# A change to a kernel

A Trainium2 kernel in raw Bass. Each change is traced through the code before it is run; then its result is given, and at the end why.

## The inputs

From the reference program:

~~~python
D_MODEL = 1024
BATCH = 1
SEQ = 256
DEPTH = 1
DEC_BATCH = 8
DEC_SEQ = 1
PAST_LEN = 2048
PAGE_SIZE = 128
N_MEM = 256
CHUNK = 128
A_GROUPS = 4
A_GROUP_DIM = 128
A_WIDTH = A_GROUPS * A_GROUP_DIM
B_PAIRS = ((128, 1), (512, 4), (2048, 16))
B_HEADS_PER_GROUP = 4
B_HEADS = B_HEADS_PER_GROUP * len(B_PAIRS)
B_HEAD_DIM = 64
B_WIDTH = B_HEADS * B_HEAD_DIM
B_OUT = B_HEADS_PER_GROUP * B_HEAD_DIM
BAND_BLOCK = 128
C_HEADS = 4
C_HEAD_DIM = 128
C_WIDTH = C_HEADS * C_HEAD_DIM
N_BRANCH = 3
REL_BUCKETS = 32
REL_MAX_DIST = 2048
N_EXPERTS = 32
TOP_K = 4
D_FF = D_MODEL
SWIGLU_LIMIT = 7.0
SWIGLU_ALPHA = 1.702
MOE_BLOCK = 128
EPS = 1e-6
NEG_INF = -1e30
IN_SPLITS = (B_WIDTH, 2 * B_WIDTH, 3 * B_WIDTH, 3 * B_WIDTH + A_WIDTH, 3 * B_WIDTH + 2 * A_WIDTH, 3 * B_WIDTH + 2 * A_WIDTH + C_WIDTH)
IN_WIDTH = 3 * B_WIDTH + 2 * A_WIDTH + C_WIDTH + N_BRANCH * D_MODEL
kernel_name = 'hybrid_gmlp_dilated_moe_step'
~~~

The reference program's inputs, by name, type and shape:

~~~text
x_prompt: float32 [1, 256, 1024]
x_sample: float32 [8, 1, 1024]
cache_win0_kv: float32 [1, 8, 128, 2, 4, 64]
cache_win1_kv: float32 [1, 8, 512, 2, 4, 64]
cache_win2_kv: float32 [1, 8, 2048, 2, 4, 64]
cache_mem_kv: float32 [1, 8, 256, 2, 4, 128]
mem_prompt: float32 [1, 256, 1024]
rel_bias: float32 [32, 12]
norm_mix: float32 [1, 1024]
norm_mem: float32 [1, 1024]
w_in: float32 [1, 1024, 6912]
ln_v_g: float32 [1, 512]
ln_v_b: float32 [1, 512]
w_spatial: float32 [1, 4, 128, 128]
b_spatial: float32 [1, 4, 128]
w_mem_kv: float32 [1, 1024, 1024]
w_branch_a: float32 [1, 512, 1024]
w_branch_b: float32 [1, 256, 1024]
w_branch_c: float32 [1, 512, 1024]
w_out: float32 [1, 1024, 1024]
norm_ffn: float32 [1, 1024]
w_router: float32 [1, 1024, 32]
b_router: float32 [1, 32]
w_gate_up: float32 [1, 32, 1024, 2048]
b_gate_up: float32 [1, 32, 2048]
w_down: float32 [1, 32, 1024, 1024]
b_down: float32 [1, 32, 1024]
norm_final: float32 [1024]
~~~

## The kernel

This version passes the check below. Parts that the changes do not touch are left out, as marked.

~~~python
import math
from contextlib import ExitStack
import concourse.bass as bass
import numpy as np
from concourse import mybir
F32 = mybir.dt.float32
BF16 = mybir.dt.bfloat16
I32 = mybir.dt.int32
U32 = mybir.dt.uint32
ALU = mybir.AluOpType
ACT = mybir.ActivationFunctionType
AX = mybir.AxisListType
P = 128
D = 1024
KD = D // P
SEQ = 256
NS = 8
NT = SEQ + NS
TILES = ((0, 128), (128, 128), (256, NS))
PAIRS = ((128, 1), (512, 4), (2048, 16))
NG = len(PAIRS)
HPG = 4
NH = NG * HPG
HD = 64
BW = NH * HD
REL_BUCKETS = 32
REL_MAX_DIST = 2048
AG = 4
NM = 256
CH = 4
CD = 128
E = 32
TOPK = 4
EPS = 1e-6
NEG = -1e30
LIMIT = 7.0
ALPHA = 1.702
C_SCALE = 1.0 / math.sqrt(CD)
B_SCALE = 1.0 / math.sqrt(HD)
SLOTS = 64
PASSES = -(-NT // SLOTS)
CHUNKS = KD + KD // 2
ROUND = 2
HALF = NS // 2
VALUE_ROUNDS = {7: 0, 11: 1, 15: 2, 17: 3}
USED = CHUNKS - 2
PAIRED = KD // 2
PARTS = 3
HANK = 384
QO, KO, VO, UO, ZO, CO, GO = 0, BW, 2 * BW, 3 * BW, 3 * BW + 512, 3 * BW + 1024, 3 * BW + 1536
def t5_bucket(dist):
    dist = np.maximum(np.asarray(dist), 0)
    exact = REL_BUCKETS // 2
    ratio = np.log(np.maximum(dist, exact) / exact) / math.log(REL_MAX_DIST / exact)
    large = np.minimum(exact + (ratio * (REL_BUCKETS - exact)).astype(np.int32), REL_BUCKETS - 1)
    return np.where(dist < exact, dist, large).astype(np.int32)
# ... lines 57 to 79 left out
    def cols(w, a, b):
        return w[0, :, a:b].rearrange("(k p) c -> p k c", p=P)
    def whole(w, p):
        return w[0].rearrange("(k p) c -> p k c", p=p)
# ... lines 84 to 92 left out
def schedule():
    s = [("vec",)] + [("memT", k) for k in range(KD)] + [("xn",)] + [("kc", h) for h in range(CH)] + [("xT", k) for k in range(KD)]
    s += [("vc", t) for t in range(2)] + [("kct", t) for t in range(2)]
    s += [("q", m) for m in range(6)] + [("rel", g) for g in range(NG)] + [("sbias",), ("wsp",)] + [("k", m) for m in range(6)]
    s += [("v", t, 0) for t in range(3)] + [("v", t, 1) for t in range(3)]
    s += [("kt", t, n) for t in range(3) for n in range(2)] + [("qc", m) for m in range(4)]
    big = [("zv", t) for t in range(3)] + [("zu", m) for m in range(4)]
    s += [("qs", 0), ("qs", 1), ("qcs",), big[0], ("qrest",), ("vts",), ("qlow",), ("selfb",)]
    big = big[1:]
    for b in range(NS):
        if b == 3:
            s += [("norm_v",)]
        s += [("sk", b), ("skc", b)]
        if b < len(big):
            s += [big[b]]
    s += [("vat",), ("sp", 0), ("sp", 1), ("sp", 2), ("sp", 3), ("slog",)]
    units = [("C", h, t) for t in range(2) for h in range(CH)] + [("B", h, t) for t in range(2) for h in range(HPG)]
    for n in range(len(units) + 2):
        if n < len(units):
            s += [("score", n, units[n])]
        if n < 16:
            s += [("p" if n % 2 == 0 else "g", "a", n // 2)]
        if 1 <= n <= len(units):
            s += [("turn", n - 1, units[n - 1])]
        if n >= 2:
            s += [("mix", n - 2, units[n - 2])]
        if n == 2:
            s += [("stop",)]
# ... lines 121 to 131 left out
            s += [("p", br, m), ("g", br, m)]
    s += [("wos", 0), ("wos", 1), ("wo", 0, 0), ("woz", 0), ("wo", 0, 1), ("woz", 1), ("scale", 0), ("hi", 2), ("hi", 0)]
    s += [("wo", 1, 0), ("xt", 2, 0), ("xt", 0, 0), ("rest", 2), ("wo", 1, 1), ("xt", 0, 1), ("xt", 1, 0), ("scale", 1), ("xt", 1, 1)]
    s += [("rest", 0), ("hi", 1), ("lo", 2), ("rt",), ("rest", 1), ("lg",), ("top",), ("lo", 0), ("lo", 1), ("pos",)]
    return s
ROTATING = {"vec", "wsp", "rel", "sbias", "memT", "kc", "xT", "vc", "kct", "q", "k", "v", "kt", "qc", "qs", "qcs", "vts",
            "selfb", "skc", "zv", "zu", "vat", "sp", "p", "g", "ssum", "svb", "svc", "svbt", "svct", "wos", "wo", "woz", "xt", "rt", "lg", "pos"}
LAST_USE = {("kc", 3): 0, ("vc", 1): 1, ("q", 3): 2, ("k", 1): 3, ("k", 5): 4, ("v", 2, 0): 5, ("v", 2, 1): 6, ("qc", 3): 7,
            ("zv", 2): 8, ("zu", 3): 9}
for _n, _br in enumerate("acb"):
    LAST_USE[("g", _br, 3)] = 10 + 3 * _n
    LAST_USE[("p", _br, 7)] = 11 + 3 * _n
    LAST_USE[("g", _br, 7)] = 12 + 3 * _n
LAST_USE[("wo", 1, 0)] = 19
LAST_USE[("wo", 1, 1)] = 20
NORMED = {2: 0, 0: 1, 1: 2}
ROWS_DONE = {("wo", 0, 0): 1, ("woz", 0): 2, ("wo", 0, 1): 3, ("woz", 1): 4, ("wo", 1, 0): 5, ("wo", 1, 1): 6}
def build(nc, I, C, O):
# ... lines 150 to 155 left out
    with ExitStack() as ctx:
        def sb(name, shape, dt=F32):
            return ctx.enter_context(nc.sbuf_tensor(name, shape, dt))
        def sem(name):
            return ctx.enter_context(nc.semaphore(name))
        weights_at = sb("weights", [P, CHUNKS * 2048])
        scratch = weights_at[:, 0:4 * 2048]
        ring = weights_at[:, 4 * 2048:CHUNKS * 2048]
        def block_view(name, p=P):
            n = block_at[name] % 4
            k = blocks[block_at[name]][1].shape[1]
            c = blocks[block_at[name]][1].shape[2]
            return ring[0:p, n * 4096:n * 4096 + k * c].rearrange("p (k c) -> p k c", k=k)
        def chunk_slot(k):
            return k if k < 4 else 4 + (k - 2) % 8
        def chunk_view(k):
            n = chunk_slot(k)
            return weights_at[:, n * 2048:(n + 1) * 2048]
        kv_b = [scratch[:, n * 1792:n * 1792 + 768].rearrange("p (g c) -> p g c", g=NG) for n in range(2)]
        kv_c = [scratch[:, n * 1792 + 768:(n + 1) * 1792].rearrange("p (t c) -> p t c", t=2) for n in range(2)]
        mixed_s = scratch[0:3 * 32 + HPG, 6656:7424]
        probs = [scratch[:, 3584 + n * 768:3584 + (n + 1) * 768] for n in range(2)]
        probs_t = [scratch[:, 5120 + n * 768:5120 + (n + 1) * 768] for n in range(2)]
        mem_tok = scratch[:, 3584:3584 + 2048].rearrange("p (t c) -> p t c", t=2)
        prod = scratch[:, 6656:6656 + 1024]
        q_parts = scratch[0:PARTS * E, 3584:4224].bitcast(BF16)
        q_mid = scratch[0:NS, 4224:4864].bitcast(BF16)
        q_rest = scratch[0:NS, 4864:6144]
        hT = sb("hT", [P, KD, NT])
        acc = hT
        merged = sb("merged", [P, KD, NT])
        memT = merged[:, :, 0:NM]
        x1 = sb("x1", [P, 3, D])
        hank = x1[:, :, :].rearrange("p t c -> p (t c)").rearrange("p (h k) -> p h k", h=NH)
# ... lines 190 to 207 left out
        ident, triu, before, flip, valid = (sq[:, 0:P], sq[:, P:2 * P], sq[:, 2 * P:3 * P], sq[:, 3 * P:4 * P],
                                            sq[:, 4 * P:4 * P + 3])
        ones = sb("ones", [P, P])
        pick_b = sb("pick_b", [PARTS * E, NS], BF16)
# ... lines 212 to 221 left out
        sels = pair[0:REL_BUCKETS, 0:(NG + 1) * P].rearrange("p (g x) -> p g x", g=NG + 1)
        hrow = scratch[0:HPG, 6656:6656 + NG * HANK].rearrange("p (g x) -> p g x", g=NG)
        stat = sb("stat", [P, 40])
        bn = sb("bn", [P, 3, 6])
        bna = sb("bna", [P, 3, 2])
        flat = merged[:, :, :].rearrange("p k t -> p (k t)")
        qs, slf = flat[0:NS, 0:BW + 512], flat[0:NS, BW + 512:2 * BW + 512]
        sbias = sb("sbias", [P, 2 * NH])
        slog = sb("slog", [NS, NH])
        sdiag = sb("sdiag", [NS, NS, NH])
        samp = sb("samp", [P, NS * NH + NS * 2 * CH])
        sB, sC = samp[:, 0:NS * NH], samp[:, NS * NH:]
        smax = sb("smax", [P, NS * NH + NS * 2 * CH])
# ... lines 235 to 264 left out
        lg = small[:, 0:96].rearrange("p (t e) -> p t e", t=3)
# ... lines 266 to 282 left out
        psum = ctx.enter_context(nc.psum_tensor("psum", [P, 8 * 512], F32))
        bank = [psum[:, n * 512:(n + 1) * 512] for n in range(4)]
        wide = [psum[:, (4 + 2 * n) * 512:(6 + 2 * n) * 512] for n in range(2)]
        p_h, p_hT, p_y, p_x = psum[:, 0:1024], psum[:, 1024:2048].rearrange("p (k s) -> p k s", k=KD), wide[0][:, 0:512], wide[0][:, 512:1024]
        p_a = [[psum[:, n * 512:n * 512 + NT] for n in pair_of] for pair_of in ((2, 3), (6, 7))]
        p_gT = wide[1][:, 0:NT]
        square_out = (wide[1], bT_all, wide[0])
        rel_rows = nc.dram_tensor("rel_rows", [NG, HPG, HANK], F32)
        s_sq, s_vecr, s_wsp, s_rel, s_sels, s_lnw, s_bsp, s_w00 = (sem("in_" + n) for n in (
            "square", "vectors", "wsp", "rel", "sample", "lnw", "bsp", "w00"))
        s_router_in, s_gfin_in, s_brow_in, s_grow_in = sem("in_router"), sem("in_gfin"), sem("in_brow"), sem("in_g_ffn_row")
        s_mem_in = [sem(f"in_mem{t}") for t in range(2)]
        s_x_in, s_xagain = sem("in_x"), sem("in_x_again")
        s_block_in = [sem(f"block_in{n}") for n in range(4)]
# ... lines 297 to 299 left out
        s_taken = [sem(f"taken{n}") for n in range(3)]
        s_done = {n: sem("ready_" + n) for n in (
            "ones", "vec", "wspT", "rel_aug", "hrow", "sbias", "xn", "memn", "memT", "xT", "kcT", "kvc", "q", "k", "v", "ktok", "qc",
            "qs", "vts", "sdiag", "selfb", "sk", "va", "vraw", "uT", "aT", "sexp", "sprob", "parmax", "bs", "cs", "th", "merged",
            "masks", "posm", "bexp", "lgs")}
        s_hstore, s_hank, s_kv_in, s_kv_used, s_out = sem("hankel_stored"), sem("in_hankel"), sem("kv_in"), sem("kv_used"), sem("out")
        s_kvin = [sem(f"kv_in{n}") for n in range(2)]
        s_qzero, s_qhi, s_qrest, s_qmid, s_qlow, s_qspread, s_qread = (
            sem("sample_q_" + n) for n in ("zeroed", "high", "rest", "mid", "low", "spread", "read"))
        s_valin = [sem(f"values_in{n}") for n in range(ROUND)]
        s_smix = sem("sample_mix")
        s_kvout, s_kvcout, s_vaout = sem("out_kv"), sem("out_memkv"), sem("out_chunk_v")
        s_copy = sem("out_shift")
        s_score, s_max, s_exp, s_prob, s_turned, s_pt, s_mixed, s_mixout = (sem("att_" + n) for n in (
            "scores", "max", "exp", "probs", "turned", "probs_t", "mixed", "out"))
# ... lines 315 to 326 left out
        s_finj, s_fin, s_finT = sem("final_turned"), sem("final_rows"), sem("final_added")
        def taken(eng, *s):
            eng.wait_ge(s_taken[job[s] % 3], job[s] // 3 + 1)
        block = ctx.enter_context(nc.Block())
        @block.sync
        def _(sp):
# ... lines 333 to 343 left out
            def shift(g, bs):
                w = PAIRS[g][0]
                if w > 512:
                    src = caches[g][0, bs.start, 1:w].rearrange("w a h c -> (w a h c)").rearrange("(e r x) -> e r x", e=16, r=8)
                    dst = O[6 + g][0, bs.start, 0:w - 1].rearrange("w a h c -> (w a h c)").rearrange("(e r x) -> e r x", e=16, r=8)
                else:
                    src = caches[g][0, bs, 1:w].rearrange("b w a h c -> b (w a h c)").rearrange("b (e x) -> e b x", e=16)
                    dst = O[6 + g][0, bs, 0:w - 1].rearrange("b w a h c -> b (w a h c)").rearrange("b (e x) -> e b x", e=16)
                sp.dma_start(dst, src).then_inc(s_copy, 16)
            for n, (name, src) in enumerate(blocks):
                if n >= 4:
                    sp.wait_ge(s_job, last_job[n - 4])
                sp.dma_start(block_view(name, src.shape[0]), src).then_inc(s_block_in[n % 4], 16)
                if 4 <= n and copies:
                    shift(*copies.pop(0))
                if name == "gc1":
                    sp.wait_ge(s_mixed, 2 * (CH + HPG))
                    sp.dma_start(x1[:, 0:2, :], I["x_prompt"][0].rearrange("(t p) c -> p t c", p=P)).then_inc(s_xagain, 16)
                    sp.dma_start(x1[0:NS, 2, :], I["x_sample"][:, 0, :]).then_inc(s_xagain, 16)
                    sp.wait_ge(s_kvcout, 16)
# ... lines 364 to 367 left out
            def chunk(e, k):
                s = chunk_slot(k)
                if k < KD:
                    src = I["w_gate_up"][0, e, k * P:(k + 1) * P, :]
                    dst = chunk_view(k)
                else:
                    r = (k - KD) * 2 * P
                    src = I["w_down"][0, e, r:r + 2 * P, :].rearrange("(p j) c -> p j c", p=P)
                    dst = chunk_view(k).rearrange("p (j c) -> p j c", j=2)
                sp.dma_start(dst, src).then_inc(s_chunk_in[s], 16)
            def chunk_dyn(e, k):
                s = chunk_slot(k)
                if k < KD:
                    src = I["w_gate_up"][0, bass.ds(e, 1), k * P:(k + 1) * P, :].rearrange("e p c -> p (e c)")
                    dst = chunk_view(k)
                else:
                    r = (k - KD) * 2 * P
                    src = I["w_down"][0, bass.ds(e, 1), r:r + 2 * P, :].rearrange("e (p j) c -> p (e j) c", p=P)
                    dst = chunk_view(k).rearrange("p (j c) -> p j c", j=2)
                sp.dma_start(dst, src).then_inc(s_chunk_in[s], 16)
# ... lines 388 to 394 left out
            def one_expert(n33, n32, e):
                for k in range(CHUNKS):
                    if k == CHUNKS - 1:
                        sp.wait_ge(s_y, n33 + 1)
                    elif k == KD - 1:
                        sp.wait_ge(s_gu, n32 * 2)
                    elif k < KD:
                        sp.wait_ge(s_used, n32 * USED + (k + 1 - USED))
                    else:
                        sp.wait_ge(s_used, n32 * USED + (k - USED))
                    chunk_dyn(e, k)
# ... lines 406 to 422 left out
        def _(pool):
# ... lines 424 to 438 left out
            taken(pool, "rel", NG - 1)
            pool.dma_start(rel_rows[:].rearrange("g h x -> h g x"), hrow).then_inc(s_hstore, 16)
            pool.wait_ge(s_hstore, 16)
            src = bass.AP(rel_rows, 0, [[1, P], [HANK, NH], [1, 2 * P]])
            taken(pool, "xT", KD - 1)
            pool.dma_start(hank, src).then_inc(s_hank, 16)
            nc.gpsimd.memset(q_parts, 0.0).then_inc(s_qzero, 1)
            def stream(a, b, rows_b, rows_c, landed):
                for g, (w, dil) in enumerate(PAIRS):
                    src = caches[g][0, b, :, a].rearrange("(j r) h c -> j r (h c)", r=dil)[:, 0, :]
                    pool.dma_start(rows_b[:, g, :], src).then_inc(landed, 16)
                src = I["cache_mem_kv"][0, b, :, a].rearrange("(t p) h c -> p t (h c)", p=P)
                pool.dma_start(rows_c, src).then_inc(landed, 16)
            def keys(b):
                if b >= 2:
                    pool.wait_ge(s_kv_used, b - 1)
                stream(0, b, kv_b[b % 2], kv_c[b % 2], s_kvin[b % 2])
            def values(b):
                if b < ROUND:
                    pool.wait_ge(s_kv_used, NS - 1 + b)
                else:
                    pool.wait_ge(s_job, job[("svc", b // ROUND - 1)] + 1)
                stream(1, b, kv_b[b % ROUND], kv_c[b % ROUND], s_valin[b % ROUND])
            keys(0)
            keys(1)
            taken(pool, "kct", 1)
            dst = O[5][0, 0].rearrange("(t p) a h c -> p t (a h c)", p=P)
            pool.dma_start(dst, kvc).then_inc(s_kvcout, 16)
            taken(pool, "v", 2, 1)
            taken(pool, "kt", 2, 1)
            for a, rows in ((0, k_tok), (1, v_tok)):
                for g, (w, _) in enumerate(PAIRS):
                    c = slice(g * 256, (g + 1) * 256)
                    first = 0 if w >= SEQ else 1
                    dst = O[2 + g][0, 0, :, a].rearrange("(t p) h c -> p t (h c)", p=P)
                    pool.dma_start(dst, rows[:, first:2, c]).then_inc(s_kvout, 16)
                    pool.dma_start(O[6 + g][0, :, w - 1, a].rearrange("b h c -> b (h c)"), rows[0:NS, 2, c]).then_inc(s_kvout, 16)
            for b in range(2, NS):
                keys(b)
            for b in range(ROUND):
                values(b)
            pool.wait_ge(s_done["va"], 1)
            pool.dma_start(O[9][0, :, 0].rearrange("b g c -> b (g c)"), va[0:NS, 2, :]).then_inc(s_vaout, 16)
            pool.wait_ge(s_done["lgs"], 1)
            nc.gpsimd.partition_all_reduce(smax[:], samp[:], P, bass.bass_isa.ReduceOp.max).then_inc(s_done["parmax"], 1)
            for b in range(ROUND, NS):
                values(b)
            pool.wait_ge(s_job, job[("rt",)] + 1)
            nc.gpsimd.memset(y_tok, 0.0).then_inc(s_yzero, 1)
            nc.gpsimd.memset(acc[:], 0.0).then_inc(s_acczero, 1)
# ... lines 489 to 495 left out
        def _(pe):
            def mm(out, lhsT, rhs, start=True, stop=True, **kw):
                return nc.tensor.matmul(out, lhsT, rhs, start=start, stop=stop, **kw)
            def turn(out, in_, n):
                return nc.tensor.transpose(out, in_, ident[0:n, 0:n])
            landed = set()
            def weights(name):
                n = block_at[name]
                if name not in landed:
                    pe.wait_ge(s_block_in[n % 4], 16 * (n // 4 + 1))
                    landed.add(name)
                return block_view(name, blocks[n][1].shape[0])
            def wide_tile(out, w, m, rhs, kn=KD):
                for k in range(kn):
                    last = mm(out, w[:, k, m * P:(m + 1) * P], rhs[:, k, :], k == 0, k == kn - 1)
                return last
            def row_tile(out, lhs, w, t, n):
                t0, tn = TILES[t]
                for k in range(KD):
                    last = mm(out[0:tn, 0:n], lhs[:, k, t0:t0 + tn], w[:, k, 0:n], k == 0, k == KD - 1)
                return last
            pe.wait_ge(s_sq, 16)
            pe.wait_ge(s_done["ones"], 2)
            for s in steps:
# ... lines 520 to 590 left out
                    taken(pe, "v", 2, 1)
                    for i in range(NH // 2):
                        last = turn(o[:, i * NS:(i + 1) * NS], v_tok[0:NS, 2, i * P:(i + 1) * P], NS)
                elif kind == "selfb":
                    pe.wait_ge(s_done["sdiag"], 1)
                    last = mm(o[:, 0:NS * NH], ones[0:NS, :], sdiag[:].rearrange("p b h -> p (b h)"))
                elif kind == "sk":
                    b, = a
                    if b == 0:
                        pe.wait_ge(s_qmid, 2)
                        pe.wait_ge(s_qlow, 1)
                    if b >= 2:
                        pe.wait_ge(s_qread, b - 1)
                    spread = pick_b[:, b:b + 1].to_broadcast([PARTS * E, P])
                    mm(wide[b % 2][:, 0:512], spread, q_parts[:, 0:512])
                    mm(wide[b % 2][:, 512:BW], spread, q_parts[:, 512:BW]).then_inc(s_qspread, 1)
                elif kind == "skc":
                    last = mm(o, pick_b[:, a[0]:a[0] + 1].to_broadcast([PARTS * E, P]), q_parts[:, BW:BW + 512])
                elif kind == "zv":
                    last = row_tile(o, hT, weights("zv"), a[0], 512)
                elif kind == "zu":
                    last = wide_tile(o[:, 0:NT], weights("zu"), a[0], hT)
                elif kind == "vat":
                    pe.wait_ge(s_done["va"], 1)
# ... lines 615 to 635 left out
                elif kind == "score":
# ... lines 637 to 639 left out
                    if what == "C":
                        mm(wide[0][:, 0:NM], qcT[:, h, t * P:(t + 1) * P], kcT[:, h, :]).then_inc(s_score, 1)
                    else:
                        pe.wait_ge(s_hank, 16)
# ... lines 644 to 701 left out
                elif kind in ("svbt", "svct"):
                    r, = a
                    pe.wait_ge(s_smix, 2 * r + (1 if kind == "svbt" else 2))
                    c0, cn = (0, 2) if kind == "svbt" else (HPG * HD, CH)
                    rows = 32 * (HALF - 1) + HPG
# ... lines 707 to 751 left out
            def gather(count):
                pe.wait_ge(s_p, count)
                for k in range(KD):
                    ks, out = slice(k * P, (k + 1) * P), p_x[:, k * SLOTS:(k + 1) * SLOTS]
                    for t in range(2):
                        for n in range(PARTS):
                            mm(out, xparts[:, n, t, ks], sel_p[:, t, :], t + n == 0, False)
                    last = mm(out, xparts[0:PARTS * E, 0, 2, ks], sel_p[0:PARTS * E, 2, :], False, True)
                last.then_inc(s_gath, 1)
            def scatter(n33, j):
                if j >= 2:
                    pe.wait_ge(s_acc, n33 * KD + 2 * (j - 1))
                cs = slice(j * P, (j + 1) * P)
                mm(p_a[j % 2][0], y_upper[:, cs], gT[0:SLOTS, :])
                mm(p_a[j % 2][1], y_lower[:, cs], gT[SLOTS:2 * SLOTS, :]).then_inc(s_scat, 1)
            def turn_gates():
                for t, (t0, tn) in enumerate(TILES):
                    last = turn(p_gT[:, t0:t0 + tn], sel_g[0:tn, t, :], tn)
                last.then_inc(s_gturn, 1)
            def column_pair(out, stationary, left, right, first, final):
                mm(out[0:SLOTS], stationary, left, first, final, skip_group_check=True)
                return mm(out[SLOTS:2 * SLOTS], stationary, right, first, final, skip_group_check=True)
# ... lines 774 to 849 left out
        def _(dve):
            done = [0]
            def seq(ins):
                done[0] += 1
                ins.then_inc(s_dve, 1)
                dve.wait_ge(s_dve, done[0])
            def rms_scale(r, n, count):
                dve.wait_ge(s_ss, count)
                nc.vector.tensor_scalar(r, r, 1.0 / n, EPS, ALU.mult, ALU.add).then_inc(s_ms, 1)
            V = nc.vector
# ... lines 860 to 870 left out
            for s in steps:
                kind, a = s[0], s[1:]
                if kind in ROTATING:
                    n = job[s]
                    o = bank[n % 3]
                    free = s_taken[n % 3]
                    def ready(n=n):
                        dve.wait_ge(s_job, n + 1)
                    def own(n=n):
                        dve.wait_ge(s_taken[n % 3], n // 3 + 1)
                if kind == "vec":
# ... lines 882 to 884 left out
                elif kind == "wsp":
                    ready()
                    V.tensor_tensor(wspT[:], o.rearrange("p (g i) -> p g i", g=AG),
                                        triu.unsqueeze(1).to_broadcast([P, AG, P]), ALU.mult).then_inc(free, 1)
                    V.tensor_copy(pick_b[:], quarters[0:PARTS * E, 0:NS])
                elif kind == "sbias":
# ... lines 891 to 921 left out
                elif kind in ("qs", "qcs"):
                    c, w = (a[0] * 384, 384) if kind == "qs" else (BW, 512)
                    ready()
                    V.tensor_copy(qs[:, c:c + w], o[0:NS, 0:w]).then_inc(free, 1)
                    own()
                    if kind == "qcs":
                        seq(V.tensor_tensor(slf, qs[:, 0:BW], k_tok[0:NS, 2, :], ALU.mult))
                        seq(V.tensor_reduce(slog[:], slf.rearrange("p (h c) -> p h c", c=HD), AX.X, ALU.add))
                        seq(V.tensor_tensor(slog[:], slog[:], sbias[0:NS, NH:2 * NH], ALU.add))
                        V.tensor_tensor(sdiag[:], ident[0:NS, 0:NS].unsqueeze(2).to_broadcast([NS, NS, NH]),
                                        slog[:].unsqueeze(1).to_broadcast([NS, NS, NH]), ALU.mult).then_inc(s_done["sdiag"], 1)
                elif kind == "qrest":
                    dve.wait_ge(s_qhi, 1)
                    V.tensor_tensor(q_rest, qs, q_parts[0:NS, :], ALU.subtract).then_inc(s_qrest, 1)
                elif kind == "qlow":
                    dve.wait_ge(s_qmid, 1)
                    V.tensor_tensor(q_parts[2 * E:2 * E + NS, :], q_rest, q_mid, ALU.subtract).then_inc(s_qlow, 1)
                elif kind == "vts":
                    ready()
                    V.tensor_copy(vts[:], o[:, 0:NH // 2 * NS].rearrange("p (i b) -> p i b", i=NH // 2)).then_inc(free, 1)
                    own()
                elif kind == "selfb":
                    ready()
                    V.tensor_copy(sself[:], o[:, 0:NS * NH]).then_inc(free, 1)
                    own()
                elif kind == "sk":
                    b, = a
                    dve.wait_ge(s_kvin[b % 2], 64 * (b // 2 + 1))
                    dve.wait_ge(s_qspread, b + 1)
                    V.tensor_tensor(prod[:, 0:BW], kv_b[b % 2].rearrange("p g c -> p (g c)"), wide[b % 2][:, 0:BW], ALU.mult).then_inc(s_qread, 1)
                    dve.wait_ge(s_qread, b + 1)
                    seq(V.tensor_reduce(sB[:, b * NH:(b + 1) * NH], prod[:, 0:BW].rearrange("p (h c) -> p h c", c=HD), AX.X, ALU.add))
                elif kind == "skc":
                    b, = a
                    ready()
                    V.tensor_tensor(prod.rearrange("p (t c) -> p t c", t=2), kv_c[b % 2], o.unsqueeze(1).to_broadcast([P, 2, 512]),
                                        ALU.mult).then_inc(free, 1)
                    own()
                    dve.sem_inc(s_kv_used, 1)
                    seq(V.tensor_reduce(sC[:, b * 8:(b + 1) * 8], prod.rearrange("p (h c) -> p h c", c=CD), AX.X, ALU.add))
                elif kind == "norm_v":
                    taken(dve, "zv", 2)
                    for t, (_, tn) in enumerate(TILES):
                        seq(V.bn_stats(bn[0:tn, t, :], va[0:tn, t, :]))
# ... lines 966 to 977 left out
                elif kind == "vat":
# ... lines 979 to 983 left out
                    V.tensor_tensor(t3, o[:, 0:AG * NS].rearrange("p (g b) -> p g b", g=AG),
                                        w00[:].unsqueeze(2).to_broadcast([P, AG, NS]), ALU.mult).then_inc(free, 1)
                    own()
                    seq(V.tensor_tensor(t3, t3, bsp[:, :, 0:1].to_broadcast([P, AG, NS]), ALU.add))
                    V.tensor_tensor(uT[:, :, SEQ:NT], uT[:, :, SEQ:NT], t3, ALU.mult).then_inc(s_done["aT"], 1)
                elif kind == "sp":
# ... lines 990 to 992 left out
                    V.tensor_tensor(t2, o[:, 0:SEQ].rearrange("p (t i) -> p t i", t=2),
                                        bsp[:, g, :].unsqueeze(1).to_broadcast([P, 2, P]), ALU.add).then_inc(free, 1)
                    own()
                    seq(V.tensor_tensor(uT[:, g, 0:SEQ], uT[:, g, 0:SEQ], tmp[1][:, 0:SEQ], ALU.mult))
# ... lines 997 to 1178 left out
            def count_over():
                n = job[("pos",)]
                seq(V.tensor_reduce(most, bank[n % 3][0:1, 3 * E:4 * E], AX.X, ALU.max))
                V.tensor_copy(over[:], most).then_inc(s_taken[n % 3], 1)
                dve.wait_ge(s_taken[n % 3], n // 3 + 1)
                dve.sem_inc(s_done["posm"], 1)
            def gate_weights():
                dve.wait_ge(s_texp, 1)
                seq(V.tensor_tensor(gw, ex, msk, ALU.mult))
                seq(V.tensor_reduce(gsum, gw, AX.X, ALU.add))
                seq(V.reciprocal(gsum, gsum))
                seq(V.tensor_tensor(gw, gw, gsum.unsqueeze(2).to_broadcast([P, 3, E]), ALU.mult))
                seq(V.tensor_scalar(gws[:], gw, 1.0 / ALPHA, None, ALU.mult))
                seq(V.memset(sel_b, 0.0))
                gate_slots = sel_g.rearrange("p t (a z e) -> p t a z e", a=2, z=2)
                seq(V.memset(sel_g, 0.0))
                V.tensor_copy(gate_slots[:, :, :, 0, :], gw.unsqueeze(2).to_broadcast([P, 3, 2, E])).then_inc(s_pg, 1)
            def select_p(b, e):
                first = iota[:, b * SLOTS:(b + 1) * SLOTS] if isinstance(b, int) else iota[:, bass.ds(b * SLOTS, SLOTS)]
                place = posm[:, :, e:e + 1] if isinstance(e, int) else posm[:, :, bass.ds(e, 1)]
                V.tensor_tensor(sel_p, first.unsqueeze(1).to_broadcast([P, 3, SLOTS]), place.to_broadcast([P, 3, SLOTS]),
                                ALU.is_equal).then_inc(s_p, 1)
            def add_up(n33, j):
                dve.wait_ge(s_scat, n33 * PAIRED + (j + 1))
                for c, part in ((j, 0), (PAIRED + j, 1)):
                    V.tensor_tensor(acc[:, c, :], p_a[j % 2][part], acc[:, c, :], ALU.add).then_inc(s_acc, 1)
# ... lines 1205 to 1245 left out
            for t, (_, tn) in enumerate(TILES):
                dve.wait_ge(s_finj, t + 1)
                V.tensor_tensor(x1[0:tn, t, :], x1[0:tn, t, :], wide[t % 2][0:tn, :], ALU.add).then_inc(s_finT, 1)
            rms_scale(stat[:, 28:31], D, 14)
            dve.wait_ge(s_rt, 6)
# ... lines 1251 to 1256 left out
        def _(act):
            A = nc.scalar
            done = [0]
            def seq(ins):
                done[0] += 1
                ins.then_inc(s_act, 1)
                act.wait_ge(s_act, done[0])
# ... lines 1264 to 1267 left out
            def squares(dst, src, junk):
                A.activation(junk, src, ACT.Square, accum_out=dst).then_inc(s_ss, 1)
# ... lines 1270 to 1281 left out
            for s in steps:
                kind, a = s[0], s[1:]
                if kind in ROTATING:
# ... lines 1285 to 1287 left out
                    def take(out, in_, name, n=n, free=free):
                        act.wait_ge(s_job, n + 1)
                        A.copy(out, in_).then_inc(free, 1)
                if kind == "xn":
                    act.wait_ge(s_ms, 2)
# ... lines 1293 to 1312 left out
                elif kind == "qcs":
                    for x in (("qs", 0), ("qs", 1), ("qcs",)):
                        taken(act, *x)
                    act.wait_ge(s_qzero, 1)
                    A.copy(q_parts[0:NS, :], qs).then_inc(s_qhi, 1)
                elif kind == "qrest":
                    act.wait_ge(s_qrest, 1)
                    A.copy(q_mid, q_rest).then_inc(s_qmid, 1)
                    A.copy(q_parts[E:E + NS, :], q_rest).then_inc(s_qmid, 1)
                elif kind in ("svb", "svc"):
                    c, w = (0, HPG * HD) if kind == "svb" else (HPG * HD, CH * CD)
                    act.wait_ge(s_job, n + 1)
                    if kind == "svb" and a[0] == 2:
                        taken(act, "svct", 0)
                    at = slice(64 * (a[0] % 2), 64 * (a[0] % 2) + 32 * (ROUND - 1) + HPG)
                    A.copy(mixed_s[at, c:c + w], o[at, 0:w]).then_inc(free, 1)
                    if a[0] % 2 == 1:
                        act.wait_ge(free, n // 3 + 1)
# ... lines 1331 to 1355 left out
                elif kind == "turn":
# ... lines 1357 to 1359 left out
                    if n2 >= 2:
                        act.wait_ge(s_mixed, n2 - 1)
                    A.copy(probs_t[n2 % 2][:, 0:w], wide[1][:, 0:w]).then_inc(s_pt, 1)
                elif kind == "g":
                    br_, m = a
# ... lines 1365 to 1369 left out
                elif kind == "wos":
                    act.wait_ge(s_job, n + 1)
                    act.wait_ge(s_bias, 1)
                    A.copy(sample_part[:, a[0], :], o).then_inc(free, 1)
                elif kind in ("wo", "woz"):
                    t, n2 = a if kind == "wo" else (2, a[0])
# ... lines 1376 to 1379 left out
                elif kind == "xt":
                    t, n2 = a
                    t0, tn = TILES[t]
                    if n2 == 1:
                        act.wait_ge(s_job, n + 1)
                        A.copy(rowsT[:, 4:8, t0:t0 + tn], o.rearrange("p (k t) -> p k t", t=tn)).then_inc(free, 1)
                elif kind == "scale":
                    g, = a
# ... lines 1388 to 1396 left out
                elif kind == "rest":
# ... lines 1398 to 1400 left out
                    if t == 2:
                        A.copy(xparts[E:E + NS, 0, 2, :], xr[0:NS, 2, :])
                    A.copy(xparts[0:tn, 1, t, :], xr[0:tn, t, :]).then_inc(s_xmid, 1)
                elif kind == "rt":
                    act.wait_ge(s_job, n + 1)
                    A.copy(lgT[:], o[:, 0:NT]).then_inc(free, 1)
                elif kind == "bias":
                    act.wait_ge(s_brow_in, 16)
                    act.wait_ge(s_vaout, 16)
                    mid = flat_qk.bitcast(BF16)[0:E, 0:2 * D]
                    A.copy(bias[0:E, 0:2 * D], brow).then_inc(s_bhi, 1)
                    act.wait_ge(s_bres, 1)
                    A.copy(mid, brow).then_inc(s_bmid, 1)
                    A.copy(bias[E:2 * E, 0:2 * D], brow).then_inc(s_bmid, 1)
                elif kind == "top":
                    act.wait_ge(s_tmax, 1)
                    A.activation(ex, ex, ACT.Exp).then_inc(s_texp, 1)
                    act.dma_start(gfin, I["norm_final"].rearrange("(a d) -> a d", a=1).to_broadcast([P, D])).then_inc(s_gfin_in, 16)
            def take_x(n33):
                act.wait_ge(s_gath, n33 + 1)
                A.copy(xg, p_x.rearrange("p (k s) -> p k s", k=KD)).then_inc(s_xf, 1)
            def take_gates(n32):
                act.wait_ge(s_gturn, n32 + 1)
                A.copy(gT, p_gT).then_inc(s_gT, 1)
# ... lines 1425 to 1451 left out
_INS = ["x_prompt", "x_sample", "cache_win0_kv", "cache_win1_kv", "cache_win2_kv", "cache_mem_kv", "mem_prompt", "rel_bias", "norm_mix",
        "norm_mem", "w_in", "ln_v_g", "ln_v_b", "w_spatial", "b_spatial", "w_mem_kv", "w_branch_a", "w_branch_b", "w_branch_c", "w_out",
        "norm_ffn", "w_router", "b_router", "w_gate_up", "b_gate_up", "w_down", "b_down", "norm_final"]
_OUTS = [(1, SEQ, D), (NS, 1, D), (1, 1, 128, 2, HPG, HD), (1, 1, 256, 2, HPG, HD), (1, 1, 256, 2, HPG, HD), (1, 1, NM, 2, CH, CD),
         (1, NS, 128, 2, HPG, HD), (1, NS, 512, 2, HPG, HD), (1, NS, 2048, 2, HPG, HD), (1, NS, 1, AG, 128)]
def kernel(**inputs):
# ... lines 1458 to 1461 left out
    for name in _INS:
        a = np.ascontiguousarray(inputs[name])
        arrays[f"in_{name}"] = a
        ins[name] = nc.dram_tensor(f"in_{name}", a.shape, mybir.dt.from_np(a.dtype), kind="ExternalInput").ap()
    for name, a in shape_constants().items():
        arrays[f"const_{name}"] = a
        consts[name] = nc.dram_tensor(f"const_{name}", a.shape, F32, kind="ExternalInput").ap()
    outs = [nc.dram_tensor(f"out_{i}", shape, F32, kind="ExternalOutput").ap() for i, shape in enumerate(_OUTS)]
# ... lines 1470 to 1473 left out
~~~

## The check

Each version is built for the chip and then run in the instruction-level simulator with its race detector on. The run must end, and the outputs must be finite and agree with the reference within bounds. A version can fail by a data race, a semaphore race, a deadlock, NaN or inf, wrong values, a read of memory that it has not written, or a refusal by the build. The simulator fills memory that was never written with NaN and refuses most reads of bytes that still belong to an earlier tile.

## Change 1, to the kernel above

~~~diff
--- before.py
+++ after.py
@@ -41,6 +41,7 @@
 PASSES = -(-NT // SLOTS)
 CHUNKS = KD + KD // 2
 ROUND = 2
+KEYS = 3
 HALF = NS // 2
 VALUE_ROUNDS = {7: 0, 11: 1, 15: 2, 17: 3}
 USED = CHUNKS - 2
@@ -99,19 +100,18 @@
     big = [("zv", t) for t in range(3)] + [("zu", m) for m in range(4)]
     s += [("qs", 0), ("qs", 1), ("qcs",), big[0], ("qrest",), ("vts",), ("qlow",), ("selfb",)]
     big = big[1:]
-    for b in range(NS):
-        if b == 3:
+    s += [("sk", 0), ("sk", 1)]
+    for b in range(2, NS):
+        s += [big[b - 2], ("sk", b), ("sdot", b - 2)]
+        if b == 5:
             s += [("norm_v",)]
-        s += [("sk", b), ("skc", b)]
-        if b < len(big):
-            s += [big[b]]
-    s += [("vat",), ("sp", 0), ("sp", 1), ("sp", 2), ("sp", 3), ("slog",)]
+    s += [("vat",), ("sp", 0), ("sp", 1), ("sp", 2), ("sp", 3), ("sdot", NS - 2), ("p", "a", 0), ("sdot", NS - 1), ("g", "a", 0), ("slog",)]
     units = [("C", h, t) for t in range(2) for h in range(CH)] + [("B", h, t) for t in range(2) for h in range(HPG)]
     for n in range(len(units) + 2):
         if n < len(units):
             s += [("score", n, units[n])]
-        if n < 16:
-            s += [("p" if n % 2 == 0 else "g", "a", n // 2)]
+        if n < 14:
+            s += [("p" if n % 2 == 0 else "g", "a", n // 2 + 1)]
         if 1 <= n <= len(units):
             s += [("turn", n - 1, units[n - 1])]
         if n >= 2:
@@ -135,7 +135,7 @@
     s += [("rest", 0), ("hi", 1), ("lo", 2), ("rt",), ("rest", 1), ("lg",), ("top",), ("lo", 0), ("lo", 1), ("pos",)]
     return s
 ROTATING = {"vec", "wsp", "rel", "sbias", "memT", "kc", "xT", "vc", "kct", "q", "k", "v", "kt", "qc", "qs", "qcs", "vts",
-            "selfb", "skc", "zv", "zu", "vat", "sp", "p", "g", "ssum", "svb", "svc", "svbt", "svct", "wos", "wo", "woz", "xt", "rt", "lg", "pos"}
+            "selfb", "zv", "zu", "vat", "sp", "p", "g", "ssum", "svb", "svc", "svbt", "svct", "wos", "wo", "woz", "xt", "rt", "lg", "pos"}
 LAST_USE = {("kc", 3): 0, ("vc", 1): 1, ("q", 3): 2, ("k", 1): 3, ("k", 5): 4, ("v", 2, 0): 5, ("v", 2, 1): 6, ("qc", 3): 7,
             ("zv", 2): 8, ("zu", 3): 9}
 for _n, _br in enumerate("acb"):
@@ -180,7 +180,7 @@
         prod = scratch[:, 6656:6656 + 1024]
         q_parts = scratch[0:PARTS * E, 3584:4224].bitcast(BF16)
         q_mid = scratch[0:NS, 4224:4864].bitcast(BF16)
-        q_rest = scratch[0:NS, 4864:6144]
+        qs, slf = scratch[0:NS, 4864:6144], prod[0:NS, 0:BW]
         hT = sb("hT", [P, KD, NT])
         acc = hT
         merged = sb("merged", [P, KD, NT])
@@ -225,7 +225,8 @@
         bn = sb("bn", [P, 3, 6])
         bna = sb("bna", [P, 3, 2])
         flat = merged[:, :, :].rearrange("p k t -> p (k t)")
-        qs, slf = flat[0:NS, 0:BW + 512], flat[0:NS, BW + 512:2 * BW + 512]
+        kv_b.append(flat[:, 0:768].rearrange("p (g c) -> p g c", g=NG))
+        kv_c.append(flat[:, 768:1792].rearrange("p (t c) -> p t c", t=2))
         sbias = sb("sbias", [P, 2 * NH])
         slog = sb("slog", [NS, NH])
         sdiag = sb("sdiag", [NS, NS, NH])
@@ -287,6 +288,8 @@
         p_a = [[psum[:, n * 512:n * 512 + NT] for n in pair_of] for pair_of in ((2, 3), (6, 7))]
         p_gT = wide[1][:, 0:NT]
         square_out = (wide[1], bT_all, wide[0])
+        spread_b = [w[:, 0:BW] for w in wide]
+        spread_c = [bank[3].rearrange("p (i c) -> p i c", i=2), psum[:, 4 * 512:].rearrange("p (i c) -> p i c", i=2)[:, :, BW:BW + 256]]
         rel_rows = nc.dram_tensor("rel_rows", [NG, HPG, HANK], F32)
         s_sq, s_vecr, s_wsp, s_rel, s_sels, s_lnw, s_bsp, s_w00 = (sem("in_" + n) for n in (
             "square", "vectors", "wsp", "rel", "sample", "lnw", "bsp", "w00"))
@@ -303,7 +306,7 @@
             "qs", "vts", "sdiag", "selfb", "sk", "va", "vraw", "uT", "aT", "sexp", "sprob", "parmax", "bs", "cs", "th", "merged",
             "masks", "posm", "bexp", "lgs")}
         s_hstore, s_hank, s_kv_in, s_kv_used, s_out = sem("hankel_stored"), sem("in_hankel"), sem("kv_in"), sem("kv_used"), sem("out")
-        s_kvin = [sem(f"kv_in{n}") for n in range(2)]
+        s_kvin = [sem(f"kv_in{n}") for n in range(KEYS)]
         s_qzero, s_qhi, s_qrest, s_qmid, s_qlow, s_qspread, s_qread = (
             sem("sample_q_" + n) for n in ("zeroed", "high", "rest", "mid", "low", "spread", "read"))
         s_valin = [sem(f"values_in{n}") for n in range(ROUND)]
@@ -354,7 +357,7 @@
                 if n >= 4:
                     sp.wait_ge(s_job, last_job[n - 4])
                 sp.dma_start(block_view(name, src.shape[0]), src).then_inc(s_block_in[n % 4], 16)
-                if 4 <= n and copies:
+                if (4 <= n < 8 or 13 <= n) and copies:
                     shift(*copies.pop(0))
                 if name == "gc1":
                     sp.wait_ge(s_mixed, 2 * (CH + HPG))
@@ -450,17 +453,18 @@
                 src = I["cache_mem_kv"][0, b, :, a].rearrange("(t p) h c -> p t (h c)", p=P)
                 pool.dma_start(rows_c, src).then_inc(landed, 16)
             def keys(b):
-                if b >= 2:
-                    pool.wait_ge(s_kv_used, b - 1)
-                stream(0, b, kv_b[b % 2], kv_c[b % 2], s_kvin[b % 2])
+                if b >= KEYS:
+                    pool.wait_ge(s_kv_used, b - KEYS + 1)
+                stream(0, b, kv_b[b % KEYS], kv_c[b % KEYS], s_kvin[b % KEYS])
             def values(b):
                 if b < ROUND:
                     pool.wait_ge(s_kv_used, NS - 1 + b)
                 else:
                     pool.wait_ge(s_job, job[("svc", b // ROUND - 1)] + 1)
                 stream(1, b, kv_b[b % ROUND], kv_c[b % ROUND], s_valin[b % ROUND])
-            keys(0)
-            keys(1)
+            taken(pool, "vc", 1)
+            for b in range(KEYS):
+                keys(b)
             taken(pool, "kct", 1)
             dst = O[5][0, 0].rearrange("(t p) a h c -> p t (a h c)", p=P)
             pool.dma_start(dst, kvc).then_inc(s_kvcout, 16)
@@ -473,7 +477,7 @@
                     dst = O[2 + g][0, 0, :, a].rearrange("(t p) h c -> p t (h c)", p=P)
                     pool.dma_start(dst, rows[:, first:2, c]).then_inc(s_kvout, 16)
                     pool.dma_start(O[6 + g][0, :, w - 1, a].rearrange("b h c -> b (h c)"), rows[0:NS, 2, c]).then_inc(s_kvout, 16)
-            for b in range(2, NS):
+            for b in range(KEYS, NS):
                 keys(b)
             for b in range(ROUND):
                 values(b)
@@ -599,13 +603,15 @@
                     if b == 0:
                         pe.wait_ge(s_qmid, 2)
                         pe.wait_ge(s_qlow, 1)
+                    spread = pick_b[:, b:b + 1].to_broadcast([PARTS * E, P])
                     if b >= 2:
-                        pe.wait_ge(s_qread, b - 1)
-                    spread = pick_b[:, b:b + 1].to_broadcast([PARTS * E, P])
-                    mm(wide[b % 2][:, 0:512], spread, q_parts[:, 0:512])
-                    mm(wide[b % 2][:, 512:BW], spread, q_parts[:, 512:BW]).then_inc(s_qspread, 1)
-                elif kind == "skc":
-                    last = mm(o, pick_b[:, a[0]:a[0] + 1].to_broadcast([PARTS * E, P]), q_parts[:, BW:BW + 512])
+                        pe.wait_ge(s_qread, 2 * (b - 2) + 1)
+                    mm(spread_b[b % 2][:, 0:512], spread, q_parts[:, 0:512])
+                    mm(spread_b[b % 2][:, 512:BW], spread, q_parts[:, 512:BW]).then_inc(s_qspread, 1)
+                    if b >= 2:
+                        pe.wait_ge(s_qread, 2 * (b - 2) + 2)
+                    mm(spread_c[b % 2][:, 0, :], spread, q_parts[:, BW:BW + 256])
+                    mm(spread_c[b % 2][:, 1, :], spread, q_parts[:, BW + 256:BW + 512]).then_inc(s_qspread, 1)
                 elif kind == "zv":
                     last = row_tile(o, hT, weights("zv"), a[0], 512)
                 elif kind == "zu":
@@ -925,6 +931,7 @@
                     V.tensor_copy(qs[:, c:c + w], o[0:NS, 0:w]).then_inc(free, 1)
                     own()
                     if kind == "qcs":
+                        dve.wait_ge(s_hstore, 16)
                         seq(V.tensor_tensor(slf, qs[:, 0:BW], k_tok[0:NS, 2, :], ALU.mult))
                         seq(V.tensor_reduce(slog[:], slf.rearrange("p (h c) -> p h c", c=HD), AX.X, ALU.add))
                         seq(V.tensor_tensor(slog[:], slog[:], sbias[0:NS, NH:2 * NH], ALU.add))
@@ -932,10 +939,10 @@
                                         slog[:].unsqueeze(1).to_broadcast([NS, NS, NH]), ALU.mult).then_inc(s_done["sdiag"], 1)
                 elif kind == "qrest":
                     dve.wait_ge(s_qhi, 1)
-                    V.tensor_tensor(q_rest, qs, q_parts[0:NS, :], ALU.subtract).then_inc(s_qrest, 1)
+                    V.tensor_tensor(qs, qs, q_parts[0:NS, :], ALU.subtract).then_inc(s_qrest, 1)
                 elif kind == "qlow":
                     dve.wait_ge(s_qmid, 1)
-                    V.tensor_tensor(q_parts[2 * E:2 * E + NS, :], q_rest, q_mid, ALU.subtract).then_inc(s_qlow, 1)
+                    V.tensor_tensor(q_parts[2 * E:2 * E + NS, :], qs, q_mid, ALU.subtract).then_inc(s_qlow, 1)
                 elif kind == "vts":
                     ready()
                     V.tensor_copy(vts[:], o[:, 0:NH // 2 * NS].rearrange("p (i b) -> p i b", i=NH // 2)).then_inc(free, 1)
@@ -944,19 +951,17 @@
                     ready()
                     V.tensor_copy(sself[:], o[:, 0:NS * NH]).then_inc(free, 1)
                     own()
-                elif kind == "sk":
+                elif kind == "sdot":
                     b, = a
-                    dve.wait_ge(s_kvin[b % 2], 64 * (b // 2 + 1))
-                    dve.wait_ge(s_qspread, b + 1)
-                    V.tensor_tensor(prod[:, 0:BW], kv_b[b % 2].rearrange("p g c -> p (g c)"), wide[b % 2][:, 0:BW], ALU.mult).then_inc(s_qread, 1)
-                    dve.wait_ge(s_qread, b + 1)
+                    dve.wait_ge(s_kvin[b % KEYS], 64 * (b // KEYS + 1))
+                    dve.wait_ge(s_qspread, 2 * b + 1)
+                    V.tensor_tensor(prod[:, 0:BW], kv_b[b % KEYS].rearrange("p g c -> p (g c)"), spread_b[b % 2], ALU.mult).then_inc(s_qread, 1)
+                    dve.wait_ge(s_qread, 2 * b + 1)
                     seq(V.tensor_reduce(sB[:, b * NH:(b + 1) * NH], prod[:, 0:BW].rearrange("p (h c) -> p h c", c=HD), AX.X, ALU.add))
-                elif kind == "skc":
-                    b, = a
-                    ready()
-                    V.tensor_tensor(prod.rearrange("p (t c) -> p t c", t=2), kv_c[b % 2], o.unsqueeze(1).to_broadcast([P, 2, 512]),
-                                        ALU.mult).then_inc(free, 1)
-                    own()
+                    dve.wait_ge(s_qspread, 2 * b + 2)
+                    V.tensor_tensor(prod.rearrange("p (t i c) -> p t i c", t=2, i=2), kv_c[b % KEYS].rearrange("p t (i c) -> p t i c", i=2),
+                                    spread_c[b % 2].unsqueeze(1).to_broadcast([P, 2, 2, 256]), ALU.mult).then_inc(s_qread, 1)
+                    dve.wait_ge(s_qread, 2 * b + 2)
                     dve.sem_inc(s_kv_used, 1)
                     seq(V.tensor_reduce(sC[:, b * 8:(b + 1) * 8], prod.rearrange("p (h c) -> p h c", c=CD), AX.X, ALU.add))
                 elif kind == "norm_v":
@@ -1317,8 +1322,8 @@
                     A.copy(q_parts[0:NS, :], qs).then_inc(s_qhi, 1)
                 elif kind == "qrest":
                     act.wait_ge(s_qrest, 1)
-                    A.copy(q_mid, q_rest).then_inc(s_qmid, 1)
-                    A.copy(q_parts[E:E + NS, :], q_rest).then_inc(s_qmid, 1)
+                    A.copy(q_mid, qs).then_inc(s_qmid, 1)
+                    A.copy(q_parts[E:E + NS, :], qs).then_inc(s_qmid, 1)
                 elif kind in ("svb", "svc"):
                     c, w = (0, HPG * HD) if kind == "svb" else (HPG * HD, CH * CD)
                     act.wait_ge(s_job, n + 1)
~~~

### Trace

1. The hunks in order:
   - `KEYS = 3` is added.
   - The schedule splits `sk` (PE) from `sdot` (DVE), drops `skc`, and moves `p/g a 0` ahead of `slog`. `skc` leaves `ROTATING`.
   - `qs` moves to scratch 4864:6144, which was `q_rest`. `slf` moves to `prod`, columns 6656:7424.
   - A third key slot is placed in `flat[:, 0:1792]`.
   - `spread_b` and `spread_c` name PSUM. There are three `s_kvin`.
   - The cache copies are issued on fewer block numbers.
   - Pool `keys` uses three slots and waits for `vc 1`.
   - PE writes four matmuls per `sk`, with two `s_qspread` increments.
   - DVE waits for `s_hstore`, works on `qs` in place, and gets the `sdot` body.
   - ACT copies from `qs`.

2. Schedule counts. `big` has six entries after the pop, and `big[b - 2]` for b = 2..7 uses 0..5. `sdot` covers 0..5 in the loop, then 6 and 7. `p/g a`: one pair moved, then n = 0..13 gives indices 1..7, so each appears once. `norm_v` follows b = 5, where `big[0]` and `big[1]` (zv 1, zv 2) are already placed. Counts agree.

3. Does the move of `qs` clobber anything? Scratch 4864:6144 overlaps `mem_tok` (3584:5632), whose PE transposes precede the `qs` jobs. `ready()` on `qs` needs `s_job >= n + 1`, so those transposes are complete. `q_parts` ends at 4224 and `q_mid` at 4864, so neither overlaps. In `qrest`, DVE overwrites `qs` after `s_qhi`, which follows ACT's copy of it. DVE's own reads for `slf` came earlier and ended with `seq`. ACT then reads after `s_qrest`, and `qlow` reads after `s_qmid` 1 without writing `qs`. Ordered.

4. Does `slf` in `prod` overwrite `hrow`? Both start at column 6656 and are 768 wide, and `hrow` is read by the store to `rel_rows`. The added `dve.wait_ge(s_hstore, 16)` closes it, and Pool's store depends only on `rel`, so no cycle appears.

5. Third slot: `flat[:, 0:1792]` lies in `merged`, width 8 * 264 = 2112, so it fits. It held `memT`. The printed `taken(pool, "vc", 1)` comes after all `kc` and `vc` jobs in PE order, so the matmuls are complete. Whether `kct` reads `memT` is in left-out lines; `LAST_USE` lists no weight block for it, which fits a turn of `kcT`. Slot 2 is filled for b = 2 and b = 5. Key 5 waits `s_kv_used >= 3`, so `sdot` 2 has read it. The values use only slots 0 and 1. `g a 0` may write `merged` after `sdot` 7 in DVE order, so slot 2 is dead by then.

6. Key semaphores: slot 0 takes b = 0, 3, 6 with targets 64, 128, 192. Slot 1 takes 1, 4, 7, and slot 2 takes 2, 5. `64 * (b // KEYS + 1)` matches four DMAs of 16 each. Reuse waits for `s_kv_used`, raised after `s_qread` shows the second product done. `values(0)` waits 7 and `values(1)` waits 8: slot 0's last key is b = 6 and slot 1's is b = 7. These match.

7. Copies: issue points become n = 4..7 and n >= 13. The length of `copies` and any later drain lie in left-out lines, so no finding rests on this.

8. Shapes and banks. `spread_b[0]` is columns 2048:2816, bank 4 and the low half of bank 5. `spread_b[1]` is bank 6 and the low half of bank 7. `spread_c[0]` is bank 3. `spread_c[1]` views columns 2048:4096 as two runs of 1024 and keeps 768:1024 of each: the high half of bank 5 and the high half of bank 7. Each matmul stays inside one bank. The byte ranges are disjoint, but bank 5 now carries `spread_b[0]` and `spread_c[1]`. All 128 partitions are written, so the quadrants coincide too.

9. Does a matmul with `start=True` in the high half of bank 5 harm the low half? The Trainium skill's PSUM page says the start clears the written bits of the bank, not the data. Every product here is a single matmul, so no partial sum is lost. Values stay right if the accesses do not meet.

10. Can PE write bank 5 while DVE reads it? First trips: PE `sk 0` issues `spread_b[0]`, increments `s_qspread` to 1, writes `spread_c[0]` to reach 2, then enters `sk 1`. For b = 1 both `if b >= 2` waits are skipped. It writes banks 6 and 7, reaching 3, then `spread_c[1][:, 0, :]` in bank 5. DVE `sdot 0` needs only `s_kvin[0] >= 64` and `s_qspread >= 1` before reading `spread_b[0]`, banks 4 and 5. No wait puts that read after PE's bank 5 write or before it.

11. Middle trip, b = 3. PE waits `s_qread >= 4`, which says `sdot 1` finished its second product, then writes `spread_c[1]` in bank 5. DVE, after the same count, does a reduce and goes to `sdot 2`, whose first product needs `s_qspread >= 5` and reads `spread_b[0]` in bank 5. PE reached 5 in `sk 2`, so that does not hold DVE back. Again unordered.

12. The other direction, b = 2. PE waits `s_qread >= 1` and writes `spread_b[0]`. DVE may already be in `sdot 1`, which needs `s_qspread` 3 then 4 and reads `spread_c[1]` in banks 5 and 7; `big[0]` delays PE before `sk 2`, which favours this. Last trip, b = 7: PE's bank 5 write after `s_qread >= 12` again faces `sdot 6` reading `spread_b[0]`. The skill's PSUM page says a TensorE write and a VectorE read on one bank and quadrant collide even at disjoint columns, and asks for a guard by bank.

13. Could the counts deadlock? PE `sk b` waits on `sdot b - 2`, which needs only `sk b - 2`, and `sdot` comes later in DVE order. The waits run out cleanly.

14. Weighing: slots, counts and moved buffers close. The bank 5 sharing stays open on nearly every trip, first at `sk 1` against `sdot 0`; the same bytes are ordered but the same bank is not. The forecast is a PSUM bank conflict between PE and DVE. The hidden copy list is a lesser doubt.

Verdict before the run: it fails with a data race (chance of passing: 27 in 100).

### Result

The version failed with a data race.

~~~text
PsumBankConflict: PSUM bank conflict (core 0): DVE READ(psum) and the earlier PE WRITE(psum) both use PSUM bank 5, partitions 0-31, and nothing orders them: the earlier instruction is PE instruction #334 and engine DVE is only synchronized with PE instructions through #329.
Prior Instruction I-969 :  PE Matmult out=[dt.float32@psum_set+2816:[[4096, 128], [1, 256]]] in=[dt.bfloat16@weights_set+7936:[[49152, 96], [1, 256]], dt.bfloat16@pick_b_set+1:[[8, 96], [0, 128]]] start_tensor_calc=True stop_tensor_calc=True tile_size=(128, 128) tile_position=(0, 0) 
Current Instruction I-2606 : DVE TensorTensor wait:S[sample_q_spread]>=1 out=[dt.float32@weights_set+6656:[[24576, 128], [1, 768]]] in=[dt.float32@weights_set:[[24576, 128], [1, 768]], dt.float32@psum_set+2048:[[4096, 128], [1, 768]]] op=AluOpType.mult  update:S[sample_q_read]++1
~~~

## Trying a fix

Step 10 found this: PE #334 is `sk 1` writing column 2816, bank 5; DVE's `sdot 0` reads 2048:2816, synchronized through #329. Bank 7 has the same slip: `spread_b[1]` with `spread_c[1]`. `spread_c` needs a bank alone, so bank 3 serves every `b`, rewritten after its read.

~~~diff
--- before.py
+++ after.py
@@ -290,5 +290,5 @@
         square_out = (wide[1], bT_all, wide[0])
         spread_b = [w[:, 0:BW] for w in wide]
-        spread_c = [bank[3].rearrange("p (i c) -> p i c", i=2), psum[:, 4 * 512:].rearrange("p (i c) -> p i c", i=2)[:, :, BW:BW + 256]]
+        spread_c = bank[3].rearrange("p (i c) -> p i c", i=2)
         rel_rows = nc.dram_tensor("rel_rows", [NG, HPG, HANK], F32)
         s_sq, s_vecr, s_wsp, s_rel, s_sels, s_lnw, s_bsp, s_w00 = (sem("in_" + n) for n in (
@@ -519,4 +519,8 @@
                     last = mm(out[0:tn, 0:n], lhs[:, k, t0:t0 + tn], w[:, k, 0:n], k == 0, k == KD - 1)
                 return last
+            def spread_mem(b):
+                picked = pick_b[:, b:b + 1].to_broadcast([PARTS * E, P])
+                mm(spread_c[:, 0, :], picked, q_parts[:, BW:BW + 256])
+                mm(spread_c[:, 1, :], picked, q_parts[:, BW + 256:BW + 512]).then_inc(s_qspread, 1)
             pe.wait_ge(s_sq, 16)
             pe.wait_ge(s_done["ones"], 2)
@@ -606,11 +610,14 @@
                     spread = pick_b[:, b:b + 1].to_broadcast([PARTS * E, P])
                     if b >= 2:
-                        pe.wait_ge(s_qread, 2 * (b - 2) + 1)
+                        pe.wait_ge(s_qread, 2 * (b - 1))
+                        spread_mem(b - 1)
                     mm(spread_b[b % 2][:, 0:512], spread, q_parts[:, 0:512])
                     mm(spread_b[b % 2][:, 512:BW], spread, q_parts[:, 512:BW]).then_inc(s_qspread, 1)
-                    if b >= 2:
-                        pe.wait_ge(s_qread, 2 * (b - 2) + 2)
-                    mm(spread_c[b % 2][:, 0, :], spread, q_parts[:, BW:BW + 256])
-                    mm(spread_c[b % 2][:, 1, :], spread, q_parts[:, BW + 256:BW + 512]).then_inc(s_qspread, 1)
+                    if b == 0:
+                        spread_mem(0)
+                elif kind == "sdot":
+                    if a[0] == NS - 2:
+                        pe.wait_ge(s_qread, 2 * (NS - 1))
+                        spread_mem(NS - 1)
                 elif kind == "zv":
                     last = row_tile(o, hT, weights("zv"), a[0], 512)
@@ -961,5 +968,5 @@
                     dve.wait_ge(s_qspread, 2 * b + 2)
                     V.tensor_tensor(prod.rearrange("p (t i c) -> p t i c", t=2, i=2), kv_c[b % KEYS].rearrange("p t (i c) -> p t i c", i=2),
-                                    spread_c[b % 2].unsqueeze(1).to_broadcast([P, 2, 2, 256]), ALU.mult).then_inc(s_qread, 1)
+                                    spread_c.unsqueeze(1).to_broadcast([P, 2, 2, 256]), ALU.mult).then_inc(s_qread, 1)
                     dve.wait_ge(s_qread, 2 * b + 2)
                     dve.sem_inc(s_kv_used, 1)
~~~

Each `spread_c` write now follows the previous `sdot`'s second product, and each `spread_b` write follows its pair's last read. `s_qspread` still reaches 2b + 1 and 2b + 2 for each `b`, ending at 16. PE's last wait, 14, stands at `sdot` 6, which needs only work from `sk` 7 and before, so no cycle appears. Left-out users of bank 3 and of `merged`, and the hidden copy list, could still reveal a second fault. Chance of passing: 77 in 100.

The patched version passed the check.

The run confirms that no unordered pair is left in the simulator on the paths that ran; the patched version was not run on a chip. It cures both bank sharings, 5 and 7. `spread_c` loses its second buffer, and `spread_b` also waits for a second product where `2 * (b - 2) + 1` would do. "`spread_c` needs a bank alone" is too strong: waits that order the accesses would also allow a shared bank. "Each" fails for the unguarded first writes. "needs only work from `sk` 7 and before" is false: `sdot` 6 follows `vat` and `sp` and needs `s_kvin`.

## Why change 1 failed

The rule, in the message and on the Trainium skill's PSUM page, is bank by quadrant. That page measures a TensorE write against a VectorE read as `PSUM_COLLISION` with wrong data when the accesses overlap in time, so a chip could be harmed too (not run). Before the change the C product used a rotating bank and, in these steps, `wide` held only B products, so the two products shared no bank.

The trace in hindsight. Step 10 decided it, with the banks of step 8. Step 4 is false: "Both start at column 6656 and are 768 wide"; `hrow` is 3 * 384 = 1152 wide, and the wait still covers it. Step 12's last trip is false: "again faces `sdot 6`"; `vat` and `sp` stand before `sdot` 6 on DVE and consume PE output issued after `sk` 7, so that pair is ordered (the wait lines of `vat` and `sp` are left out, but the kernel before the change passed the race detector with those reads). Step 13 is false: "needs only `sk b - 2`"; `sdot` also waits on `s_kvin`. Step 4's "depends only on `rel`", step 5 on `kct` and step 7 on `copies` rested on left-out lines; the pass of the patched version settles them for the simulator.

To carry over. When a change places PSUM views, list each view's banks and quadrants. Where two different engines access one bank and quadrant, check that the waits order those accesses, the first unguarded trips included, even where columns are disjoint.
